# Nine-stage stack of gated FFNs and linear, sparse and latent attention mixers

A Trainium2 kernel in Tile, and a series of changes to it. Each change is traced through the code, then its result is given.

The kernel runs nine stages over 256 tokens of width 1024, held as two row tiles: gated FFNs, and the mixers `mixer_gla`, `mixer_dsa` and `mixer_mla`. Weights arrive by DMA, are mostly split by ScalarE and VectorE into high and low parts, and are multiplied into PSUM banks, many of them through `mm3` in three matmuls per product. The stage `m0` builds its 128 by 128 score blocks `S8` from a base level and six levels in `LEVELS`; `prepare_decay` makes the decay factors, `prepare_queries` fills the rotating `qb` buffers, `prepare_level` fills the keys in `kz`, and `level` multiplies the two and places the result in `S8` under a mask. Tiles take their slots from pools by tag, in the order of their first writes. Reads and writes of one tile are ordered as the code writes them, while other ready work may move.

## The inputs

The reference program's inputs, by name, type and shape:

~~~text
x: float32 [1, 256, 1024]
positions: int32 [1, 256]
ffn1_norm: float32 [2, 1024]
ffn1_wi: float32 [2, 1024, 5632]
ffn1_wo: float32 [2, 2816, 1024]
mix_norm: float32 [2, 1024]
ffn2_norm: float32 [2, 1024]
ffn2_wi: float32 [2, 1024, 5632]
ffn2_wo: float32 [2, 2816, 1024]
even_w_in: float32 [1, 1024, 2064]
gla_gate_w: float32 [1, 16, 256]
gla_gate_b: float32 [1, 256]
gla_out_norm: float32 [1, 512]
pool_w: float32 [1, 4, 128, 128]
pool_scale: float32 [1, 512]
even_w_out: float32 [1, 1024, 1024]
odd_w_in: float32 [1, 1024, 1860]
odd_w_out: float32 [1, 1024, 1024]
final_norm: float32 [1024]
positions_2: int32 [1, 256]
ffn1_norm_2: float32 [1, 1024]
ffn1_w_gate_2: float32 [1, 1024, 2816]
ffn1_w_up_2: float32 [1, 1024, 2816]
ffn1_w_down_2: float32 [1, 2816, 1024]
mix_norm_2: float32 [1, 1024]
w_in_2: float32 [1, 1024, 3944]
mla_q_lat_norm_2: float32 [1, 192]
mla_w_qb_2: float32 [1, 192, 768]
mla_kv_lat_norm_2: float32 [1, 128]
mla_w_kvb_2: float32 [1, 128, 1024]
mla_q_nope_gain_2: float32 [1, 64]
mla_q_rope_gain_2: float32 [1, 32]
mla_k_nope_gain_2: float32 [1, 64]
mla_k_rope_gain_2: float32 [1, 32]
fox_q_gain_2: float32 [1, 64]
fox_k_gain_2: float32 [1, 64]
fox_b_f_2: float32 [1, 8]
w_branch_mla_2: float32 [1, 512, 1024]
w_branch_fox_2: float32 [1, 512, 1024]
b_gate_2: float32 [1, 2, 1024]
w_o_2: float32 [1, 1024, 1024]
ffn2_norm_2: float32 [1, 1024]
ffn2_w_gate_2: float32 [1, 1024, 2816]
ffn2_w_up_2: float32 [1, 1024, 2816]
ffn2_w_down_2: float32 [1, 2816, 1024]
~~~

## The kernel

This version passes the check below. Parts that the changes do not touch are left out, as marked.

~~~python
from contextlib import ExitStack
import numpy as np
import concourse.bass as bass
import concourse.tile as tile
from concourse import mybir
from concourse._compat import with_exitstack
F32 = mybir.dt.float32
F32R = mybir.dt.float32r
I32 = mybir.dt.int32
AF = mybir.ActivationFunctionType
ALU = mybir.AluOpType
AX = mybir.AxisListType
PSUM = bass.MemoryType.PSUM
P = 128
D = 1024
KD = 8
NT = 2
NFU = 22
PAIRS = (0, 1, 10)
HALF = 512
EPS = 1e-6
PIECE = 512
NEG = -1e30
TAKEN = -3e38
BEHIND = {("m2", "gate"): 1, ("m0", "o"): 3, ("m1", "o"): 2}
ALL_STAGES = ("f0", "m0", "f1", "f2", "m1", "f3", "f4", "m2", "f5")
GAIN_ROW = {s: i for i, s in enumerate(ALL_STAGES)}
FINAL_ROW = 9
LEVELS = (128, 64, 32, 16, 8, 4)
EV_U = 388
EV_COLS = 4 * EV_U
IDX_A = 324
MLA_A = 360
WINDOWS = (2, 4, 8, 16)
C_IDENT, C_TRI, C_CAUS, C_INV = 0, 128, 256, 512
C_COLS = 592
M_BAND, M_LEVEL, M_BASE = 0, 1536, 1920
M_COLS = 2048
E_POOLW, E_GB, E_PS = 0, 512, 514
R_ROWS = (192, 128, 32, 32, 8)
def block_plan(stages):
    plan = []
    for s in stages:
# ... lines 44 to 60 left out
        elif s == "m1":
# ... lines 62 to 66 left out
            for j in range(4):
                plan.append(((s, "o", j), 2048))
        else:
            for kh in range(2):
                plan.append(((s, "a", 0, kh), 4 * MLA_A))
# ... lines 72 to 85 left out
def macaron_kernel(ctx, tc, stages, x, wstream, gains, consts, mconsts, pos, e_small, e_gw, e_on,
# ... lines 87 to 91 left out
    V = nc.vector
# ... lines 93 to 97 left out
    cst = ctx.enter_context(tc.tile_pool(name="cst", bufs=1))
    rawp = ctx.enter_context(tc.tile_pool(name="raw", bufs=3))
    wp = ctx.enter_context(tc.tile_pool(name="w", bufs=4))
    xtp = ctx.enter_context(tc.tile_pool(name="xt", bufs=2))
    gp = ctx.enter_context(tc.tile_pool(name="gain", bufs=1))
    tmp = ctx.enter_context(tc.tile_pool(name="tmp", bufs=2))
    psA = ctx.enter_context(tc.tile_pool(name="psA", bufs=4, space=PSUM))
    psG = ctx.enter_context(tc.tile_pool(name="psG", bufs=2, space=PSUM))
    psT = ctx.enter_context(tc.tile_pool(name="psT", bufs=2, space=PSUM))
    uid = [0]
    def T(pool, cols, tag, dt=F32, parts=P, bufs=None):
        uid[0] += 1
        shape = [parts] + (list(cols) if isinstance(cols, (list, tuple)) else [cols])
        kw = {} if bufs is None else {"bufs": bufs}
        return pool.tile(shape, dt, tag=tag, name=f"{tag}_{uid[0]}", **kw)
    def bank(pool):
        return T(pool, HALF, {id(psA): "acc", id(psG): "g", id(psT): "t"}[id(pool)])
    wcache = {}
    def W(key, pool=None):
# ... lines 117 to 124 left out
        with ExitStack() as order:
            for m in marks[-1 - behind] if behind else ():
                order.enter_context(tc.issue_after(m))
            split_block(key, off, n, step, hi, lo, pool)
# ... lines 129 to 131 left out
    def front():
        want = {mybir.EngineType.Activation, mybir.EngineType.DVE}
        found = []
        for i in reversed(nc.cur_bb.bb.instructions):
            if i.engine in want:
                want.discard(i.engine)
                found.append(i)
                if not want:
                    break
        return found
    def split_block(key, off, n, step, hi, lo, pool):
        src = wstream[off:off + P * n].rearrange("(p n) -> p n", p=P)
        for s in range(2):
            raw = T(pool, 1024, "raw", bufs=4) if pool else T(rawp, 1024, "raw")
            nc.sync.dma_start(raw[:, :step], src[:, s * step:(s + 1) * step])
            for c0 in range(0, step, PIECE):
                c1 = min(step, c0 + PIECE)
                sl = slice(s * step + c0, s * step + c1)
                last["hi"] = nc.scalar.copy(hi[:, sl], raw[:, c0:c1])
                last["lo"] = V.tensor_tensor(lo[:, sl], raw[:, c0:c1], hi[:, sl].bitcast(F32), op=ALU.subtract)
    def W3(key, k, n):
        hi, lo = W(key)
        return (hi[:, :k * n].rearrange("p (k n) -> p k n", n=n),
                lo[:, :k * n].rearrange("p (k n) -> p k n", n=n))
    def mm3(o_, ah, al, bh, bl, first, last):
        mm(o_, lhsT=ah, rhs=bh, start=first, stop=False)
        mm(o_, lhsT=ah, rhs=bl, start=False, stop=False)
        mm(o_, lhsT=al, rhs=bh, start=False, stop=last)
    def split_to(hi, lo, src):
        last["split"] = nc.scalar.copy(hi, src)
        V.tensor_tensor(lo, src, hi.bitcast(F32), op=ALU.subtract)
    last = {}
    def tsl(t):
        return slice(t * P, (t + 1) * P)
# ... lines 166 to 172 left out
    def load_gain(row, pool=None, tag="gain"):
        g = T(pool or gp, D, tag)
        nc.scalar.dma_start(g, gains[row].partition_broadcast(P))
        return g
    def rsqrt_of(ms, n, tag):
        rs = T(tmp, n, tag)
        nc.gpsimd.tensor_tensor(rs, ms, nhalf[:, :n], op=ALU.pow)
        return rs
    def inv_rms(t):
        ss = T(tmp, 2, "ss")
        for s in range(2):
            sq = T(tmp, HALF, "sq", bufs=1)
            act(sq, h[t][:, s * HALF:(s + 1) * HALF], AF.Square, scale=1.0 / 32.0,
                accum_out=ss[:, s:s + 1])
        ms = T(tmp, 1, "ms")
        V.scalar_tensor_tensor(ms, ss[:, 0:1], EPS, ss[:, 1:2], op0=ALU.add, op1=ALU.add)
        return rsqrt_of(ms, 1, "rs")
    def transpose_split(src, hi, lo, n):
        pt = bank(psT)
        for k in range(n):
            pe_t(pt[:, k * P:(k + 1) * P], src[:, k * P:(k + 1) * P], ident)
        split_to(hi, lo, pt[:, :n * P].rearrange("p (k n) -> p k n", n=P))
    def norm_to(t, gain, xt):
        rs = inv_rms(t)
        xns = []
        for s in range(2):
            sl = slice(s * HALF, (s + 1) * HALF)
            xns.append(T(tmp, HALF, "xn"))
            last["xn"] = V.scalar_tensor_tensor(xns[s], h[t][:, sl], rs, gain[:, sl], op0=ALU.mult, op1=ALU.mult)
        return Turns([lambda s=s: to_xt(xns[s], xt, t, s) for s in range(2)])
    def to_xt(xn, xt, t, s):
        transpose_split(xn, xt[0][:, 4 * s:4 * s + 4, tsl(t)], xt[1][:, 4 * s:4 * s + 4, tsl(t)], 4)
    def new_xt():
        both = T(xtp, [KD, 2, NT * P], "xt", F32R)
        return both[:, :, 0], both[:, :, 1], both.rearrange("p k a n -> p k (a n)")
    nexts, late, tail = {}, [], []
    class Turns:
        def __init__(self, parts):
            self.parts = list(parts)
        def one(self):
            if self.parts:
                self.parts.pop(0)()
        def __call__(self):
            while self.parts:
                self.one()
    def finish():
        if tail:
            tail.pop()()
    def finish_at(*at):
        turns = tail.pop() if tail else None
        return lambda k: turns.one() if turns and k in at else None
    def prepare(si):
        if si < len(stages):
            st = stages[si]
            nexts[si] = {"gain": load_gain(GAIN_ROW[st]), "xt": None}
    def xt_of(si):
        if nexts[si]["xt"] is None:
            nexts[si]["xt"] = new_xt()
        return nexts[si]["xt"]
    def after(si, t, acc, scale):
# ... lines 233 to 246 left out
        for n in range(2):
            sl = slice(n * HALF, (n + 1) * HALF)
            if scale is None:
                V.tensor_tensor(h[t][:, sl], acc[n], h[t][:, sl], op=ALU.add)
            else:
                V.scalar_tensor_tensor(h[t][:, sl], acc[n], scale, h[t][:, sl], op0=ALU.mult, op1=ALU.add)
            if final:
# ... lines 254 to 269 left out
            def settle():
                act(h[t], h[t], AF.Copy, scale=rs[:, 0:1])
                nc.gpsimd.tensor_tensor(h[t], h[t], final, op=ALU.mult)
# ... lines 273 to 277 left out
    def proj(dst, key, n, xt, t, hook=None):
        for kh in range(2):
            wh, wl = W3(key + (kh,), 4, n)
            for k in range(4):
                kk = 4 * kh + k
                if hook:
                    hook(kk)
                mm3(dst, xt[0][:, kk, tsl(t)], xt[1][:, kk, tsl(t)], wh[:, k], wl[:, k], kk == 0, kk == 7)
# ... lines 286 to 297 left out
    def bc(ap, axis, shape):
        return ap.unsqueeze(axis).to_broadcast(shape)
    def start(pool):
# ... lines 301 to 315 left out
        def stir(n):
            for _ in range(n):
                keep(mm(spare, lhsT=idle[:, :P], rhs=idle, start=True, stop=True))
# ... lines 319 to 323 left out
        for kh in range(2):
# ... lines 325 to 328 left out
            for s in range(2):
                raw = T(pool, 1024, "raw", bufs=4) if kh else T(rawp, 1024, "raw")
                step = 1024 if kh else PIECE
                for c in range(0, 1024, step):
                    nc.sync.dma_start(raw[:, c:c + step], src[:, s * 1024 + c:s * 1024 + c + step])
                for c in range(2):
                    raws[kh, 2 * s + c] = raw[:, c * PIECE:(c + 1) * PIECE]
        def w_hi(kh, i):
            hi = wcache[stages[0], "gp", 0, kh][0]
            keep(nc.scalar.copy(hi[:, i * PIECE:(i + 1) * PIECE], raws[kh, i]))
        def w_lo(kh, i, eng=V):
            hi, lo = [z[:, i * PIECE:(i + 1) * PIECE] for z in wcache[stages[0], "gp", 0, kh]]
            keep(eng.tensor_tensor(lo, raws[kh, i], hi.bitcast(F32), op=ALU.subtract))
        def x_n(t, s):
            xn[t, s] = T(pool, HALF, "xns", bufs=4)
            keep(V.scalar_tensor_tensor(xn[t, s], h[t][:, half[s]], rs[t], gb[s], op0=ALU.mult, op1=ALU.mult))
        def x_tr(t, s):
            pt[t, s] = bank(psT)
            for k in range(4):
                keep(pe_t(pt[t, s][:, tsl(k)], xn[t, s][:, tsl(k)], ident))
        def x_part(t, s):
            to = [z[:, 4 * s:4 * s + 4, tsl(t)] for z in xt_of(0)[:2]]
            return to, pt[t, s].rearrange("p (k n) -> p k n", n=P)
        def x_hi(t, s):
            (hi, lo), src_ = x_part(t, s)
            keep(nc.scalar.copy(hi, src_))
        def x_lo(t, s):
            (hi, lo), src_ = x_part(t, s)
            keep(V.tensor_tensor(lo, src_, hi.bitcast(F32), op=ALU.subtract))
        def x_rs(t):
            ss = T(tmp, 2, "ss")
            keep(act(T(tmp, HALF, "sq", bufs=1), h[t][:, half[0]], AF.Square, scale=1.0 / 32.0,
                     accum_out=ss[:, 0:1]))
            keep(V.tensor_tensor_reduce(out=T(pool, HALF, "sqv"), in0=h[t][:, half[1]], in1=h[t][:, half[1]],
                                        scale=1.0 / D, scalar=0.0, op0=ALU.mult, op1=ALU.add,
                                        accum_out=ss[:, 1:2]))
            ms = T(tmp, 1, "ms")
            keep(V.scalar_tensor_tensor(ms, ss[:, 0:1], EPS, ss[:, 1:2], op0=ALU.add, op1=ALU.add))
            rs.append(rsqrt_of(ms, 1, "rs"))
# ... lines 368 to 403 left out
    def ffn(si):
# ... lines 405 to 408 left out
        fp = ctx2.enter_context(tc.tile_pool(name=f"ffn{si}", bufs=2, reuse_waits="tile"))
# ... lines 410 to 412 left out
        def glu(ps_g, ps_u, n):
            th = T(fp, 256, "th")
            act(th[:, :n], ps_g, AF.Tanh, scale=0.5)
            sg = T(fp, 256, "sg")
            V.scalar_tensor_tensor(sg[:, :n], th[:, :n], 1.0, ps_g, op0=ALU.add, op1=ALU.mult)
            hu = T(fp, 256, "hu", bufs=3)
            V.scalar_tensor_tensor(hu[:, :n], sg[:, :n], 0.5, ps_u, op0=ALU.mult, op1=ALU.mult)
            return hu
        def hid(p):
            if p not in hh:
                hh[p] = [T(fp, [2, NT * P], f"hid{a}", F32R, bufs=3) for a in "hl"]
            return hh[p]
# ... lines 425 to 442 left out
        def g_tr(p, t):
            hu = pend.pop((p, t))
            pt = bank(psT)
            for m in range(2):
                pe_t(pt[:, tsl(m)], hu[:, tsl(m)], ident)
            hi, lo = hid(p)
            split_to(hi[:, :, tsl(t)], lo[:, :, tsl(t)], pt[:, :256].rearrange("p (m n) -> p m n", n=P))
# ... lines 450 to 457 left out
                    mm(ps[:, :256], lhsT=wl[:, k, tsl(m)], rhs=xt[0][:, k], start=False, stop=k == 7)
                half = T(fp, 256, "half")
                nc.scalar.copy(half, ps[:, 256:])
                gu.append(T(fp, 256, f"gu{m}"))
                V.tensor_tensor(gu[m], ps[:, :256], half, op=ALU.add)
            hu = glu(gu[0], gu[1], 256)
            hi, lo = hid(u // 2)
            split_to(hi[:, u % 2], lo[:, u % 2], hu)
        def down(u, t, half=(0, 1)):
            if t not in acc:
                acc[t] = [bank(psA) for _ in range(2)]
            wh, wl = W3((st, "d", u // 2), 2, D)
            a, b = [z[:, u % 2, tsl(t)] for z in hh[u // 2]]
            for n in half:
                sl = slice(n * HALF, (n + 1) * HALF)
                mm3(acc[t][n], a, b, wh[:, u % 2, sl], wl[:, u % 2, sl], cnt[t, n] == 0, cnt[t, n] == NFU - 1)
                cnt[t, n] += 1
        if si == 0:
            begin = start(fp)
            for p in range(2):
                for kh in range(2):
                    if p == 0:
                        next(begin)
                        if kh:
                            with ExitStack() as order:
                                for m in front():
                                    order.enter_context(tc.issue_after(m))
                                W((st, "gp", 1, 0), fp)
                    for t in range(NT):
                        g_as(p, t, parts=(kh,))
                        if p and kh == 0:
                            g_tr(0, t)
                        if p and kh and t == 0:
                            with ExitStack() as order:
                                for m in front():
                                    order.enter_context(tc.issue_after(m))
                                W((st, "d", 0))
                        if p == 0 and kh and t == 0:
                            with ExitStack() as order:
                                for m in front():
                                    order.enter_context(tc.issue_after(m))
                                W((st, "gp", 1, 1))
            g_tr(1, 0)
            with ExitStack() as order:
                for m in front():
                    order.enter_context(tc.issue_after(m))
                prepare(1)
        else:
            seq = ((0, 0), (1, 0), (0, 1), (1, 1))
            for i, pt_ in enumerate(seq):
                g_as(*pt_, finish_at(2, 5) if i == 1 else lambda k: None)
                if i:
                    g_tr(*seq[i - 1])
        down(0, 0)
        down(1, 0)
        g_tr(1, 1)
        down(0, 1)
        down(1, 1)
        c = PAIRS[-1]
        a, b = 2 * c, 2 * c + 1
        for u in range(4, a):
            g_ws(u)
            if u == 8:
                with ExitStack() as order:
                    for m in front():
                        order.enter_context(tc.issue_after(m))
                    while late:
                        late.pop(0)()
                    if st == "f1":
                        rotary_tables()
            down(u - 2, 0)
            down(u - 2, 1)
        down(a - 2, 0)
        g_as(c, 0)
        down(a - 1, 0)
        g_as(c, 1, lambda k: g_tr(c, 0) if k == 2 else None, (0,))
        if si + 1 == len(stages):
            g_as(c, 1, parts=(1,))
            down(a, 0)
            down(b, 0)
            after(si, 0, acc[0], 0.5)
            for n in range(2):
                for u in (a - 2, a - 1, a, b):
                    if u == a and n == 0:
                        g_tr(c, 1)
                    down(u, 1, (n,))
            after(si, 1, acc[1], 0.5)
            return
        down(a, 0)
        down(b, 0)
        fin = after(si, 0, acc[0], 0.5)
        g_as(c, 1, parts=(1,))
        down(a - 2, 1)
        down(a - 1, 1)
        g_tr(c, 1)
        fin()
        down(a, 1)
        down(b, 1)
        tail.append(after(si, 1, acc[1], 0.5))
    def mixer_gla(si):
        st = stages[si]
        xt = xt_of(si)
        prepare(si + 1)
        sp = ctx2.enter_context(tc.tile_pool(name="gla", bufs=1, reuse_waits="tile"))
        mc = T(sp, M_COLS, "mc")
        nc.scalar.dma_start(mc, mconsts)
        es = T(sp, E_PS + 4, "es")
        nc.scalar.dma_start(es, e_small)
        gw = T(sp, 256, "gw", parts=16)
        nc.scalar.dma_start(gw, e_gw)
        on = T(sp, HALF, "on")
        nc.scalar.dma_start(on, e_on.partition_broadcast(P))
        pj = [T(sp, EV_COLS, f"pj{t}") for t in range(NT)]
        uu = [p[:, 16:16 + HALF] for p in pj]
        vv = [p[:, 528:528 + HALF] for p in pj]
        gg = [p[:, 1040:1040 + HALF] for p in pj]
        def unit(u, t, hook=None):
            ps = bank(psG)
            proj(ps[:, :EV_U], (st, "p", u), EV_U, xt, t, hook)
            dst = pj[t][:, u * EV_U:(u + 1) * EV_U]
            nc.scalar.copy(dst, ps[:, :EV_U])
        qk = [T(sp, HALF, f"qk{j}") for j in range(2)]
        def qk_unit(j):
            wh, wl = W3((st, "qk", j), 8, 256)
            ps = bank(psG)
            for m in range(2):
                for k in range(KD):
                    mm3(ps[:, m * 256:(m + 1) * 256], wh[:, k, tsl(m)], wl[:, k, tsl(m)],
                        xt[0][:, k], xt[1][:, k], k == 0, k == 7)
            act(qk[j], ps, AF.Copy, scale=(0.125, 1.0)[j])
        unit(0, 0)
        unit(1, 0, finish_at(3, 5))
        unit(0, 1)
        pt = bank(psT)
        for t in range(NT):
            pe_t(pt[:16, tsl(t)], pj[t][:, :16], ident)
        aT = T(sp, 256, "aT", parts=16)
        V.tensor_copy(aT, pt[:16, :256])
        zp = bank(psT)
        for m in range(2):
            mm(zp[:, m * 256:(m + 1) * 256], lhsT=gw[:, tsl(m)], rhs=aT, start=True, stop=True)
        az = T(sp, HALF, "az")
        mn = T(sp, HALF, "mn")
        for m in range(2):
            sl = slice(m * 256, (m + 1) * 256)
            gb = es[:, E_GB + m:E_GB + m + 1]
            act(az[:, sl], zp[:, sl], AF.Abs, bias=gb)
            V.tensor_scalar(mn[:, sl], zp[:, sl], gb, 0.0, op0=ALU.add, op1=ALU.min)
        act(az, az, AF.Exp, scale=-1.0)
        act(az, az, AF.Ln, bias=1.0)
        V.tensor_tensor(mn, mn, az, op=ALU.subtract)
        ones = T(sp, P, "ones")
        nc.gpsimd.memset(ones, 1.0)
        bb = T(sp, HALF, "bb")
        for c in range(4):
            V.tensor_tensor_scan(bb[:, tsl(c)], ones, mn[:, tsl(c)], 0.0, op0=ALU.mult, op1=ALU.add)
        S = T(sp, 2 * HALF, "S")
        nc.gpsimd.memset(S, 0.0)
        S8 = S.rearrange("p (e i) -> p e i", i=P)
        halves = (slice(0, 64), slice(64, P))
        def cleared(tag, cols=HALF):
            z = T(sp, cols, tag)
            nc.gpsimd.memset(z, 0.0)
            return z
        qb = [cleared(f"qb{i}") for i in range(3)]
        kz = [cleared(f"kz{i}") for i in range(2)]
        qb0 = cleared("qbb", 2 * HALF)
        dqs, dks = [], []
        def prepare_decay(li):
            hf = LEVELS[li] // 2
            bl = bb.rearrange("p (n c s) -> p n c s", c=2, s=hf)
            ref = bl[:, :, 0, hf - 1:hf].to_broadcast([P, HALF // (2 * hf), hf])
            for z, a, b in ((dqs, bl[:, :, 1], ref), (dks, ref, bl[:, :, 0])):
                d = T(sp, 256, "dq", bufs=3) if z is dqs else T(sp, 256, f"dk{li}")
                V.tensor_tensor(d.rearrange("p (n s) -> p n s", s=hf), a, b, op=ALU.subtract)
                act(d, d, AF.Exp, scale=1.0 / 16.0)
                z.append(d)
        b4 = bb.rearrange("p (n c) -> p n c", c=2)
        d2 = T(sp, 256, "dq", bufs=3)
        V.tensor_tensor(d2, b4[:, :, 1], b4[:, :, 0], op=ALU.subtract)
        V.tensor_scalar(d2, d2, -960.0, None, op0=ALU.max)
        e2 = T(sp, HALF, "az")
        act(e2[:, :256], d2, AF.Exp, scale=1.0 / 16.0)
        act(e2[:, 256:], d2, AF.Exp, scale=-1.0 / 16.0)
        unit(1, 1)
        qk_unit(0)
        for par, r in enumerate(halves):
            dst = qb0.rearrange("p (c e n d) -> p c e n d", c=4, e=2, d=2)[r, :, par]
            src = qk[0].rearrange("p (c n d) -> p c n d", c=4, d=2)[r]
            nc.gpsimd.tensor_copy(dst[:, :, :, 0], src[:, :, :, 0])
            V.tensor_tensor(dst[:, :, :, 1], src[:, :, :, 1],
                            e2[:, :256].rearrange("p (c n) -> p c n", c=4)[r], op=ALU.mult)
        def prepare_queries(li):
            hf, n1 = LEVELS[li] // 2, P // LEVELS[li]
            for par, r in enumerate(halves):
                V.tensor_tensor(
                    qb[li % 3].rearrange("p (c e n s) -> p c e n s", c=4, e=2, s=hf)[r, :, par],
                    qk[0].rearrange("p (c n d s) -> p c n d s", c=4, n=n1, d=2)[r, :, :, 1],
                    dqs[li].rearrange("p (c n s) -> p c n s", c=4, n=n1)[r], op=ALU.mult)
        for li in range(len(LEVELS)):
            prepare_decay(li)
            if li < 3:
                prepare_queries(li)
        qk_unit(1)
        kd0 = T(sp, HALF, "kd0")
        o2 = kd0.rearrange("p (n c) -> p n c", c=2)
        s2 = qk[1].rearrange("p (n c) -> p n c", c=2)
        nc.gpsimd.tensor_copy(o2[:, :, 0], s2[:, :, 0])
        V.tensor_tensor(o2[:, :, 1], s2[:, :, 1], e2[:, 256:], op=ALU.mult)
        def base_level():
            for t in range(NT):
                ps = bank(psA)
                for m in range(2):
                    c = m * NT + t
                    mm(ps[:, m * 256:(m + 1) * 256], lhsT=kd0[:, tsl(c)], rhs=qb0[:, c * 256:(c + 1) * 256],
                       start=True, stop=True)
                V.copy_predicated(S8[:, 4 * t:4 * t + 4], bc(mc[:, M_BASE:M_BASE + P].bitcast(I32), 1, [P, 4, P]),
                                  ps.rearrange("p (e i) -> p e i", i=P))
        levels = {}
        def prepare_level(li):
            hf = LEVELS[li] // 2
            kd = kz[li % 2]
            k4 = [z.rearrange("p (n c s) -> p n c s", c=2, s=hf)[:, :, 0] for z in (kd, qk[1])]
            V.tensor_tensor(k4[0], k4[1], dks[li].rearrange("p (n s) -> p n s", s=hf), op=ALU.mult)
            levels[li] = (kd, qb[li % 3], hf)
        def level(li):
            kd, qd, hf = levels.pop(li)
            ps = bank(psA)
            for t in range(NT):
                for m in range(2):
                    c = m * NT + t
                    mm(ps[:, (t * 2 + m) * P:(t * 2 + m + 1) * P], lhsT=kd[:, tsl(c)], rhs=qd[:, tsl(c)],
                       start=True, stop=True)
            msk = mc[:, M_LEVEL + 64 * li:M_LEVEL + 64 * (li + 1)].bitcast(I32)
            V.copy_predicated(
                S8.rearrange("p e (n c s) -> p e n c s", c=2, s=hf)[:, :, :, 1],
                bc(msk, 1, [P, 8, 64]).rearrange("p e (n s) -> p e n s", s=hf),
                ps.rearrange("p (e n s) -> p e n s", e=8, s=hf))
        mix = new_xt()
        pTs = [T(sp, HALF, "mn"), T(sp, HALF, "pT")]
        def pool_window(g2):
            ps = bank(psG)
            for gi in range(2):
                g = 2 * g2 + gi
                bands = [mc[:, M_BAND + (3 * g + i) * P:M_BAND + (3 * g + i + 1) * P] for i in range(3)]
                base = gi * 256
                mm(ps[:, base:base + P], lhsT=uu[0][:, tsl(g)], rhs=bands[0], start=True, stop=True)
                mm(ps[:, base + P:base + 256], lhsT=uu[1][:, tsl(g)], rhs=bands[1], start=True, stop=False)
                mm(ps[:, base + P:base + 256], lhsT=uu[0][:, tsl(g)], rhs=bands[2], start=False, stop=True)
            nc.scalar.copy(pTs[g2], ps)
        def pool_mix(g2):
            ps = bank(psG)
            for gi in range(2):
                g = 2 * g2 + gi
                mm(ps[:, gi * 256:(gi + 1) * 256], lhsT=es[:, E_POOLW + g * P:E_POOLW + (g + 1) * P],
                   rhs=pTs[g2][:, gi * 256:(gi + 1) * 256], start=True, stop=True)
            for gi in range(2):
                g = 2 * g2 + gi
                src = ps[:, gi * 256:(gi + 1) * 256]
                sc = es[:, E_PS + g:E_PS + g + 1]
                act(mix[0][:, 4 + g], src, AF.Copy, scale=sc)
                V.scalar_tensor_tensor(mix[1][:, 4 + g], src, sc, mix[0][:, 4 + g].bitcast(F32),
                                       op0=ALU.mult, op1=ALU.subtract)
        prepare_level(0)
        unit(2, 0)
        base_level()
        level(0)
        prepare_queries(3)
        prepare_level(1)
        prepare_level(2)
        pool_window(0)
        unit(2, 1)
        level(1)
        prepare_queries(4)
        prepare_level(3)
        level(2)
        prepare_queries(5)
        prepare_level(4)
        pool_mix(0)
        unit(3, 0)
        level(3)
        prepare_level(5)
        pool_window(1)
        level(4)
        level(5)
        unit(3, 1)
        pool_mix(1)
        gn = []
        for t in range(NT):
            th = T(sp, HALF, "gth")
            act(th, gg[t], AF.Tanh, scale=0.5)
            V.scalar_tensor_tensor(th, th, 1.0, gg[t], op0=ALU.add, op1=ALU.mult)
            V.scalar_tensor_tensor(gg[t], th, 0.5, on, op0=ALU.mult, op1=ALU.mult)
            gn.append(gg[t])
        def gla_out(t):
            ps = bank(psG)
            for m in range(2):
                if t:
                    ml = slice(m * 256, (m + 1) * 256)
                    mm(ps[:, ml], lhsT=qe[:, tsl(m)], rhs=S1[:, ml], start=True, stop=False)
                for hd in (2 * m, 2 * m + 1):
                    mm(ps[:, tsl(hd)], lhsT=S8[:, 4 * t + hd], rhs=vv[t][:, tsl(hd)], start=t == 0,
                       stop=t == 0 or hd % 2 == 1)
            sq = T(sp, HALF, "gth")
            act(sq, ps, AF.Square, scale=P ** -0.5)
            ss = T(sp, 4, "gss", bufs=2)
            V.tensor_reduce(ss, sq.rearrange("p (e d) -> p e d", d=P), axis=AX.X, op=ALU.add)
            V.tensor_scalar(ss, ss, EPS, None, op0=ALU.add)
            rs = rsqrt_of(ss, 4, "grs")
            y = T(sp, HALF, "gy", bufs=2)
            for hd in range(4):
                V.scalar_tensor_tensor(y[:, tsl(hd)], ps[:, tsl(hd)], rs[:, hd:hd + 1], gn[t][:, tsl(hd)],
                                       op0=ALU.mult, op1=ALU.mult)
            return lambda: transpose_split(y, mix[0][:, 0:4, tsl(t)], mix[1][:, 0:4, tsl(t)], 4)
        fin0 = gla_out(0)
        b3 = bb.rearrange("p (m t i) -> p m t i", m=2, t=NT)
        q3 = qk[0].rearrange("p (m t i) -> p m t i", m=2, t=NT)
        k3 = qk[1].rearrange("p (m t i) -> p m t i", m=2, t=NT)
        kd1 = T(sp, 256, "dk0")
        kd1v = kd1.rearrange("p (m i) -> p m i", m=2)
        V.tensor_tensor(kd1v, b3[:, :, 0, P - 1:P].to_broadcast([P, 2, P]), b3[:, :, 0], op=ALU.subtract)
        act(kd1, kd1, AF.Exp, scale=1.0 / 16.0)
        V.tensor_tensor(kd1v, kd1v, k3[:, :, 0], op=ALU.mult)
        pt = bank(psT)
        for m in range(2):
            pe_t(pt[:, tsl(m)], kd1[:, tsl(m)], ident)
        kdT = T(sp, 256, "dk2")
        nc.scalar.copy(kdT, pt[:, :256])
        sps = bank(psT)
        S1 = T(sp, HALF, "S1")
        nc.gpsimd.memset(S1, 0.0)
        for m in range(2):
            ml = slice(m * 256, (m + 1) * 256)
            mm(sps[:, ml], lhsT=kdT[:, tsl(m)], rhs=vv[0][:, ml], start=True, stop=True)
        for par in range(2):
            r = slice(par * 64, par * 64 + 64)
            nc.scalar.copy(S1.rearrange("p (m e d) -> p m e d", m=2, e=2)[r, :, par],
                           sps.rearrange("p (m e d) -> p m e d", m=2, e=2)[r, :, par])
        qe = T(sp, 256, "qe")
        qev = qe.rearrange("p (m i) -> p m i", m=2)
        act(qev, b3[:, :, 1], AF.Exp, scale=1.0 / 16.0)
        V.tensor_tensor(qev, qev, q3[:, :, 1], op=ALU.mult)
        fin1 = gla_out(1)
        acc = [[bank(psA) for _ in range(2)] for _ in range(NT)]
        out_proj(acc[0], mix, 0, st, (2, 3), True, False)
        fin0()
        out_proj(acc[1], mix, 1, st, (2, 3), True, False)
        fin1()
        out_proj(acc[0], mix, 0, st, (0, 1), False, True)
        fin = after(si, 0, acc[0], None)
        out_proj(acc[1], mix, 1, st, (0, 1), False, True, lambda j, k: fin.one() if (j, k) == (1, 1) else None)
        fin()
        tail.append(after(si, 1, acc[1], None))
    rot = {}
    def rotary_tables():
        pi = T(cst, 4, "posi", I32)
        nc.scalar.dma_start(pi, pos)
        pf = T(cst, 4, "posf")
        V.tensor_copy(pf, pi)
        n = 2 * 64 + 2 * 16
        tabs = T(cst, [2, n], "tabs")
        magic = 12582912.0
        i2pi = 0.15915494309189535
        c1, c2, c3 = 6.28125, 0.0019350051879882812, 3.019916050561733e-07
        half_pi = 1.5707963267948966
        with tc.tile_pool(name="rot", bufs=1, reuse_waits="tile") as rp:
            ang = T(rp, n, "ang")
            for s in range(2):
                w, i0, base = ((64, 0, 0), (16, 64, 128))[s]
                for t in range(NT):
                    V.tensor_scalar(ang[:, base + t * w:base + (t + 1) * w], cc[:, C_INV + i0:C_INV + i0 + w],
                                    pf[:, 2 * s + t:2 * s + t + 1], None, op0=ALU.mult)
            for j in range(2):
                kk = T(rp, n, f"kk{j}")
                if j == 0:
                    V.tensor_scalar(kk, ang, i2pi, 0.25, op0=ALU.mult, op1=ALU.add)
                    V.tensor_scalar(kk, kk, magic, None, op0=ALU.add)
                else:
                    V.tensor_scalar(kk, ang, i2pi, magic, op0=ALU.mult, op1=ALU.add)
                V.tensor_scalar(kk, kk, magic, None, op0=ALU.subtract)
                rr = T(rp, n, f"rr{j}")
                V.scalar_tensor_tensor(rr, kk, -c1, ang, op0=ALU.mult, op1=ALU.add)
                V.scalar_tensor_tensor(rr, kk, -c2, rr, op0=ALU.mult, op1=ALU.add)
                V.scalar_tensor_tensor(rr, kk, -c3, rr, op0=ALU.mult, op1=ALU.add)
                if j == 0:
                    V.tensor_scalar(rr, rr, half_pi, None, op0=ALU.add)
                V.tensor_scalar(rr, rr, 3.1415925, -3.1415925, op0=ALU.min, op1=ALU.max)
                act(tabs[:, j], rr, AF.Sin)
        for t in range(NT):
            rot["att", t] = [tabs[:, j, t * 64:(t + 1) * 64] for j in range(2)]
            rot["idx", t] = [tabs[:, j, t * 64:(t + 1) * 64:2] for j in range(2)]
            rot["mla", t] = [tabs[:, j, 128 + t * 16:128 + (t + 1) * 16] for j in range(2)]
    def rope(pool, dst, src, heads, hw, tabs, tag, bufs=1, eng=None):
        eng = eng or V
        shape = [P, heads, 2, hw]
        n = heads * 2 * hw
        both = T(pool, 2 * n, tag, bufs=bufs)
        xcv, xsv = [both[:, j * n:(j + 1) * n].rearrange("p (e c f) -> p e c f", c=2, f=hw) for j in range(2)]
        for tab, z in zip(tabs, (xcv, xsv)):
            tb = tab.unsqueeze(1).unsqueeze(1) if len(tab.shape) == 2 else tab.unsqueeze(1)
            eng.tensor_tensor(z, src, tb.to_broadcast(shape), op=ALU.mult)
        eng.tensor_tensor(dst[:, :, 0], xcv[:, :, 0], xsv[:, :, 1], op=ALU.subtract)
        eng.tensor_tensor(dst[:, :, 1], xcv[:, :, 1], xsv[:, :, 0], op=ALU.add)
    def masked_softmax(pool, ps, mask, n, w, scale, ssum, bufs):
        sm = T(pool, HALF, "sm", bufs=bufs)
        mx = T(pool, 8, "mx", bufs=bufs)
        heads = [sm[:, i * w:(i + 1) * w] for i in range(n)]
# ... lines 865 to 871 left out
    def mixer_dsa(si):
# ... lines 873 to 875 left out
        sp = ctx2.enter_context(tc.tile_pool(name="dsa", bufs=1, reuse_waits="tile"))
# ... lines 877 to 891 left out
            def fin():
                pt = bank(psT)
                for m in range(3):
                    pe_t(pt[:, tsl(m)], r[:, tsl(m)], ident)
                nc.scalar.copy(qiT[t], pt[:, :256])
                nc.scalar.copy(kiT[:, tsl(t)], pt[:, 256:384])
# ... lines 898 to 905 left out
            def fin():
                pt = bank(psT)
                for m in range(2):
                    pe_t(pt[:, tsl(m)], r[:, tsl(m)], ident)
                nc.scalar.copy(kT[:, :, tsl(t)], pt[:, :256].rearrange("p (g n) -> p g n", n=P))
# ... lines 911 to 918 left out
            def fin():
                pt = bank(psT)
                for m in range(4):
                    pe_t(pt[:, tsl(m)], r[:, tsl(m)], ident)
                nc.scalar.copy(qT[t][:, 4 * u:4 * u + 4], pt.rearrange("p (g n) -> p g n", n=P))
            return fin
        def select(t):
# ... lines 926 to 928 left out
            for m in range(2):
                for par in range(2):
                    r = slice(par * 64, par * 64 + 64)
                    mm(both[par][:, m * w:(m + 1) * w], lhsT=qiT[t][r, tsl(m)], rhs=kiT[r, :w], start=True, stop=True)
            for par in range(2):
                act(rl[:, par * HALF:par * HALF + 2 * w], both[par][:, :2 * w], AF.Relu)
            isc = [T(sp, 256, f"isc{t}{i}") for i in range(2)]
            cur = caus[t]
# ... lines 937 to 942 left out
            def rounds(lo, hi):
                for r in range(lo, hi):
                    m = m8[:, 8 * r:8 * r + 8]
                    V.max(out=m, in_=cur)
                    V.match_replace(out=cur, in_to_replace=m, in_values=cur, imm_value=TAKEN)
                if hi == 8:
                    V.tensor_scalar(bias[t], cur, -2e38, NEG, op0=ALU.is_gt, op1=ALU.mult)
                    V.tensor_tensor(bias[t], bias[t], caus[t], op=ALU.add)
# ... lines 951 to 953 left out
        def scores(t, g):
# ... lines 955 to 958 left out
            for b0 in range(0, 4, n):
                ps = bank(psG if t and g else psA)
                for i in range(n):
                    mm(ps[:, i * w:(i + 1) * w], lhsT=qT[t][:, 4 * g + b0 + i], rhs=kT[:, g, :w],
# ... lines 963 to 969 left out
        def values(t, g):
            pts = []
            for s in range(t + 1):
# ... lines 973 to 976 left out
                if s:
                    V.tensor_copy(pT, pt)
                else:
                    nc.scalar.copy(pT, pt)
                pts.append(pT)
# ... lines 982 to 986 left out
        fa0 = unit_a(0)
        fk0 = unit_kv(0, finish_at(5, 6))
        fa0()
        fa1 = unit_a(1)
# ... lines 991 to 1025 left out
    def mixer_mla(si):
# ... lines 1027 to 1029 left out
        sp = ctx2.enter_context(tc.tile_pool(name="mla", bufs=1, reuse_waits="tile"))
# ... lines 1031 to 1045 left out
        def unit_a(t):
            ps = bank(psG)
            proj(ps[:, :MLA_A], (st, "a", 0), MLA_A, xt, t)
            nc.scalar.copy(pa[t], ps[:, :MLA_A])
            V.tensor_tensor(lf[:, 8 * t:8 * t + 8], ps[:, 352:360], row[:, 384:392], op=ALU.add)
# ... lines 1051 to 1079 left out
        def to_channels(src, w, dst, scale):
            for g in range(2):
# ... lines 1082 to 1084 left out
                sv = pt[:w].rearrange("p (e n) -> p e n", n=P)
                if scale is None:
                    V.tensor_copy(dst[:w, 4 * g:4 * g + 4], sv)
                else:
                    act(dst[:w, 4 * g:4 * g + 4], sv, AF.Copy, scale=scale)
        qtabs = {}
# ... lines 1091 to 1097 left out
        def mla_q(t):
# ... lines 1099 to 1116 left out
            G = nc.gpsimd
# ... lines 1118 to 1145 left out
        def scores(br, t, g):
            kw, qT_, kT_, scale = (96, qT, kT, 96 ** -0.5) if br == 0 else (66, fqT, fkT, 0.125)
            w = P * (t + 1)
            n = 4 // (t + 1)
# ... lines 1150 to 1159 left out
        def values(br, t, g):
            v_ = vt if br == 0 else fv
            if g == 0:
                opsd[br, t] = bank(psA)
            ops = opsd[br, t]
            pts = []
            for s in range(t + 1):
# ... lines 1167 to 1170 left out
                if s:
                    V.tensor_copy(pT, pt)
                else:
                    nc.scalar.copy(pT, pt)
                pts.append(pT)
# ... lines 1176 to 1179 left out
        def outputs(br, t):
            ops = opsd[br, t]
            rc = T(sp, 8, "rc", bufs=2)
            V.reciprocal(rc, sums[br, t])
            y = T(sp, HALF, "sqq", bufs=2)
            V.tensor_tensor(y.rearrange("p (e d) -> p e d", d=64), ops.rearrange("p (e d) -> p e d", d=64),
                            bc(rc, 2, [P, 8, 64]), op=ALU.mult)
            return lambda: transpose_split(y, yT[0][:, 4 * br:4 * br + 4, tsl(t)],
                                           yT[1][:, 4 * br:4 * br + 4, tsl(t)], 4)
# ... lines 1189 to 1219 left out
        unit_a(0)
        fox_unit(0, 0, finish_at(5, 6))
        unit_a(1)
        latents(0)
# ... lines 1224 to 1326 left out
    for si, st in enumerate(stages):
        if stages[si:si + 2] == ("f3", "f4"):
            finp = span.enter_context(tc.tile_pool(name="fin", bufs=1, reuse_waits="tile"))
        with ExitStack() as ctx2:
# ... lines 1331 to 1336 left out
            elif st == "m1":
                if not rot:
                    rotary_tables()
                mixer_dsa(si)
            else:
                if not rot:
                    rotary_tables()
# ... lines 1344 to 1346 left out
def shape_constants():
# ... lines 1348 to 1358 left out
    for g, w in enumerate(WINDOWS):
# ... lines 1360 to 1365 left out
        for j, m in enumerate(mats):
            mc[:, M_BAND + (3 * g + j) * P:M_BAND + (3 * g + j + 1) * P] = m
    for li, L in enumerate(LEVELS):
        right = i[(i % L) >= L // 2]
        left = (i % L) < L // 2
        mc[:, M_LEVEL + 64 * li:M_LEVEL + 64 * (li + 1)] = (
            left[:, None] & (i[:, None] // L == right[None, :] // L))
    mc[:, M_BASE:M_BASE + P] = (i[:, None] // 2 == i[None, :] // 2) & (i[:, None] <= i[None, :])
    return cc, mc
def ktiles(w, n):
    return w.reshape(n, P, w.shape[1]).transpose(1, 0, 2)
def arrange(inp, stages):
    a = {k: np.asarray(v) for k, v in inp.items()}
    ffns = {}
    for li in range(2):
        for nm, s in (("ffn1", "f0" if li == 0 else "f2"), ("ffn2", "f1" if li == 0 else "f3")):
            wi = a[nm + "_wi"][li]
            ffns[s] = (wi[:, :2816], wi[:, 2816:], a[nm + "_wo"][li])
    for nm, s in (("ffn1", "f4"), ("ffn2", "f5")):
        ffns[s] = (a[nm + "_w_gate_2"][0], a[nm + "_w_up_2"][0], a[nm + "_w_down_2"][0])
# ... lines 1386 to 1394 left out
    def block(key):
# ... lines 1396 to 1408 left out
        if kind == "a":
            src = idx if s == "m1" else lat
            return ktiles(src[key[3] * 512:(key[3] + 1) * 512], 4)
        if kind == "p":
# ... lines 1413 to 1448 left out
def kernel(**inputs):
# ... lines 1450 to 1453 left out
    for name, v in arrange(inputs, ALL_STAGES).items():
        v = np.ascontiguousarray(v)
        arrays[f"in_{name}_dram"] = v
        args.append(nc.dram_tensor(f"in_{name}_dram", v.shape, mybir.dt.from_np(v.dtype), kind="ExternalInput").ap())
    args.append(nc.dram_tensor("out_0_dram", (NT * P, D), F32, kind="ExternalOutput").ap())
# ... lines 1459 to 1463 left out
~~~

## The check

Each version is built for the chip and then run in the instruction-level simulator with its race detector on. The run must end, and the outputs must be finite and agree with the reference within bounds. A version can fail by a data race (a PSUM bank conflict among them), a semaphore race, a deadlock, NaN or inf, wrong values, a read of memory that it has not written, or a refusal by the build. The simulator fills memory that was never written with NaN and refuses most reads of bytes that still belong to an earlier tile. Tile gives a tile its slot at its first write; tiles of one tag take their slots in the order in which the code first writes them, while other ready work may be reordered; a deadlock over slots is found when the kernel is built.

## Change 1, to the kernel above

~~~diff
--- before.py
+++ after.py
@@ -619,9 +619,9 @@
             z = T(sp, cols, tag)
             nc.gpsimd.memset(z, 0.0)
             return z
-        qb = [cleared(f"qb{i}") for i in range(3)]
+        qb = [cleared(f"qb{i}") for i in range(4)]
         kz = [cleared(f"kz{i}") for i in range(2)]
-        qb0 = cleared("qbb", 2 * HALF)
+        qb0 = cleared("qb0", 2 * HALF)
         dqs, dks = [], []
         def prepare_decay(li):
             hf = LEVELS[li] // 2
@@ -651,12 +651,12 @@
             hf, n1 = LEVELS[li] // 2, P // LEVELS[li]
             for par, r in enumerate(halves):
                 V.tensor_tensor(
-                    qb[li % 3].rearrange("p (c e n s) -> p c e n s", c=4, e=2, s=hf)[r, :, par],
+                    qb[li % 4].rearrange("p (c e n s) -> p c e n s", c=4, e=2, s=hf)[r, :, par],
                     qk[0].rearrange("p (c n d s) -> p c n d s", c=4, n=n1, d=2)[r, :, :, 1],
                     dqs[li].rearrange("p (c n s) -> p c n s", c=4, n=n1)[r], op=ALU.mult)
         for li in range(len(LEVELS)):
             prepare_decay(li)
-            if li < 3:
+            if li < 4:
                 prepare_queries(li)
         qk_unit(1)
         kd0 = T(sp, HALF, "kd0")
@@ -679,7 +679,7 @@
             kd = kz[li % 2]
             k4 = [z.rearrange("p (n c s) -> p n c s", c=2, s=hf)[:, :, 0] for z in (kd, qk[1])]
             V.tensor_tensor(k4[0], k4[1], dks[li].rearrange("p (n s) -> p n s", s=hf), op=ALU.mult)
-            levels[li] = (kd, qb[li % 3], hf)
+            levels[li] = (kd, qb[li % 4], hf)
         def level(li):
             kd, qd, hf = levels.pop(li)
             ps = bank(psA)
@@ -722,16 +722,15 @@
         unit(2, 0)
         base_level()
         level(0)
-        prepare_queries(3)
+        prepare_queries(4)
         prepare_level(1)
         prepare_level(2)
         pool_window(0)
         unit(2, 1)
         level(1)
-        prepare_queries(4)
+        prepare_queries(5)
         prepare_level(3)
         level(2)
-        prepare_queries(5)
         prepare_level(4)
         pool_mix(0)
         unit(3, 0)
~~~

The change widens the `qb` rotation from three buffers to four, retags the `qb0` tile from `"qbb"` to `"qb0"`, prepares level 3's queries in the loop and moves the calls for levels 4 and 5 earlier. Two things are to be checked: whether each `qb[li % 4]` is rewritten only after its earlier level has read it, and whether every tile tagged `"qb0"` can get its slot.

The decay loop fills `qb[0]` to `qb[3]` with levels 0 to 3. `prepare_queries(4)` rewrites `qb[4 % 4]`, which is `qb[0]`, after `level(0)`, and `prepare_queries(5)` rewrites `qb[1]` after `level(1)`. Each rewrite stands after the buffer's earlier reader and before `level(4)` or `level(5)`, so the rotation holds.

`cleared` passes no `bufs`, and the pool `gla` has `bufs=1`, so the tag `"qb0"` has one slot. Two tiles ask for it: `qb[0]`, cleared first, and the tile of `cleared("qb0", 2 * HALF)`. The second tile's memset needs the slot that `qb[0]` holds until its last readers, the matmuls of `level(4)`.

Those matmuls first write a `psA` bank of tag `"acc"`. Tiles of one tag are first written in code order, so the two `"acc"` banks of `base_level()` come before it. Their matmuls read `rhs=qb0[:, c * 256:(c + 1) * 256]`, the second tile. The memset waits for `level(4)`, `level(4)` for `base_level()`, and `base_level()` for the memset: the circle is closed.

Verdict: it deadlocks.

Result: the version deadlocked.

~~~text
DeadlockException: Deadlock detected!
Tile qb0_424_2194 (needed by I-2195, InstMemset from kernel.py::620) is waiting for a slot of tag 'qb0' of pool 'gla' (bufs=1); all of that tag's slots are held by qb0_418_2182.
Tile gain_543_2933 (needed by I-2934, InstDMACopy from kernel.py::175) is waiting for a slot of tag 'gain' of pool 'gain' (bufs=1); all of that tag's slots are held by gain_380_1991.
Tile dk2_495_2686 (needed by I-2687, InstTensorCopy from kernel.py::784) is waiting for a slot of tag 'dk2' of pool 'gla' (bufs=1); all of that tag's slots are held by dk2_438_2315.
Tile raw_548_2947 (needed by I-2948, InstDMACopy from kernel.py::146) is waiting for a slot of tag 'raw' of pool 'raw' (bufs=3); all of that tag's slots are held by raw_524_2839, raw_525_2845, raw_547_2941.
[cut]
~~~

## Change 2, to the kernel above

~~~diff
--- before.py
+++ after.py
@@ -656,7 +656,7 @@
                     dqs[li].rearrange("p (c n s) -> p c n s", c=4, n=n1)[r], op=ALU.mult)
         for li in range(len(LEVELS)):
             prepare_decay(li)
-            if li < 3:
+            if li < 4:
                 prepare_queries(li)
         qk_unit(1)
         kd0 = T(sp, HALF, "kd0")
~~~

The change raises the bound in the decay loop so that `prepare_queries(3)` also runs there, and keeps the later call after `level(0)`. Two things are to be checked: whether `dqs[3]` still holds its `"dq"` slot at the later `prepare_queries(3)`, and whether `qb[0]` holds level 0's queries when the matmuls of `level(0)` read it.

The tag `"dq"` has 3 slots, first written in the order `d2`, `dqs[0]` to `dqs[5]`. `dqs[3]` is now read by two `prepare_queries(3)` calls, so it keeps its slot until the call after `level(0)`. `dqs[4]` and `dqs[5]` need two more slots. `prepare_queries(1)` and `prepare_queries(2)` have read `dqs[1]` and `dqs[2]` for the last time earlier in the loop, so the three tiles fit and the later call finds its factors.

`prepare_queries(li)` writes `qb[li % 3]`, and 3 % 3 is 0. In the loop `prepare_queries(0)` fills `qb[0]`, and `prepare_queries(3)` then overwrites the same rows and columns, before `level(0)` is reached. Column j of a 64-column group should hold token 64 + j for level 0, where `hf` is 64. With `hf` 8 it holds token 16 * (j // 8) + 8 + j % 8, scaled by `dqs[3]`.

`level(0)` multiplies these by the level 0 keys in `kz[0]` and places them in `S8` as tokens 64 to 127. The later repeat serves only `level(3)`. `gla_out` reads finite but wrong scores.

Verdict: it gives wrong values.

Result: the version gave wrong values.

~~~text
output 0 (1, 256, 1024): relative error 8.166e-01 (under 2e-2 is asked for); farthest at (0, 194, 470): -50.413509368896484 for 93.85820770263672
~~~

## Change 3, to the kernel above

~~~diff
--- before.py
+++ after.py
@@ -585,8 +585,7 @@
                     mm3(ps[:, m * 256:(m + 1) * 256], wh[:, k, tsl(m)], wl[:, k, tsl(m)],
                         xt[0][:, k], xt[1][:, k], k == 0, k == 7)
             act(qk[j], ps, AF.Copy, scale=(0.125, 1.0)[j])
-        unit(0, 0)
-        unit(1, 0, finish_at(3, 5))
+        unit(0, 0, finish_at(6, 7))
         unit(0, 1)
         pt = bank(psT)
         for t in range(NT):
~~~

The change removes the call `unit(1, 0, finish_at(3, 5))` and passes `finish_at(6, 7)` to `unit(0, 0)` instead. Two things are to be checked: whether the pending turns have all written their part of `xt` before `unit(0, 1)` reads it, and whether every column of `pj[0]` read through `uu[0]`, `vv[0]` and `gg[0]` has been written.

`finish_at` pops the pending `Turns`, and its hook calls `turns.one()` at each listed `kk`. The `Turns` of `norm_to` has two parts, and `finish_at(6, 7)` makes two calls, as `finish_at(3, 5)` did. `proj` runs the hook for `kk` 0 to 7, so both fall inside `unit(0, 0)`, which reads `xt` only at `tsl(0)`. `unit(0, 1)` stands after them, so this place holds.

`unit(u, t)` copies into `pj[t][:, u * EV_U:(u + 1) * EV_U]` with `EV_U` 388. For `pj[0]` the calls left are units 0, 2 and 3, which write columns 0:388, 776:1164 and 1164:1552. Columns 388:776 have no writer. `uu[0]` is columns 16:528 and `vv[0]` is 528:1040, so both reach into the gap; `gg[0]` starts at 1040 and is whole.

In `pool_window(1)` the matmul with g = 2 reads `uu[0][:, tsl(g)]`, columns 272:400, of which 388:400 were never written. Those bytes of `gla` still belong to an earlier tile, from a stage pool that `ctx2` has closed, and the read is refused. A chip would multiply stale data there.

Verdict: it reads memory that it has not written, or goes out of bounds.

Result: the version read memory that it had not written, or went out of bounds.

~~~text
RuntimeError: Attempt to read data for sbuf tensor pj0_385_2004 (id: 333) accessed memory that's potentially conflicting with
  - raw_42_230 (line 112, id: 38)
~~~

## Change 4, to the kernel above

~~~diff
--- before.py
+++ after.py
@@ -628,12 +628,12 @@
             bl = bb.rearrange("p (n c s) -> p n c s", c=2, s=hf)
             ref = bl[:, :, 0, hf - 1:hf].to_broadcast([P, HALF // (2 * hf), hf])
             for z, a, b in ((dqs, bl[:, :, 1], ref), (dks, ref, bl[:, :, 0])):
-                d = T(sp, 256, "dq", bufs=3) if z is dqs else T(sp, 256, f"dk{li}")
+                d = T(sp, 256, "dq", bufs=2) if z is dqs else T(sp, 256, f"dk{li}")
                 V.tensor_tensor(d.rearrange("p (n s) -> p n s", s=hf), a, b, op=ALU.subtract)
                 act(d, d, AF.Exp, scale=1.0 / 16.0)
                 z.append(d)
         b4 = bb.rearrange("p (n c) -> p n c", c=2)
-        d2 = T(sp, 256, "dq", bufs=3)
+        d2 = T(sp, 256, "d2")
         V.tensor_tensor(d2, b4[:, :, 1], b4[:, :, 0], op=ALU.subtract)
         V.tensor_scalar(d2, d2, -960.0, None, op0=ALU.max)
         e2 = T(sp, HALF, "az")
~~~

The change cuts the `"dq"` tag from three slots to two and gives `d2` a tag of its own. Two things are to be checked: whether `prepare_queries(3)`, the last reader of `dqs[3]`, can run without waiting on the first write of `dqs[5]`, and whether `d2` keeps its slot until both `Exp` activations into `e2` have read it.

The tag `"dq"` has 2 slots for `dqs[0]` to `dqs[5]`. `dqs[2]`, `dqs[3]` and `dqs[4]` take the slots of `dqs[0]`, `dqs[1]` and `dqs[2]`, whose readers `prepare_queries(0)` to `prepare_queries(2)` stand earlier in the loop. `dqs[5]` needs the slot of `dqs[3]`, freed by `prepare_queries(3)`, which stands later.

That call needs `qk[0]`, `dqs[3]` and the end of `level(0)`'s reads of `qb[0]`. `level(0)` needs `kz[0]`, made from `dks[0]` and `qk[1]`, and an `"acc"` bank behind those of `base_level()`, which reads `kd0` and `qb0`. None of these reads `dqs[5]`, and `dks[5]` has its own tag `"dk5"`. Ready work may pass the waiting subtraction, so `prepare_queries(3)` runs, the slot is freed, and `dqs[5]` is written ahead of `prepare_queries(5)`, which reads it.

`d2` is the only tile of tag `"d2"` in `gla`. No other tile can claim its slot, so it keeps it through the clamp and both `Exp` activations into `e2`. Its 1 KiB per partition equals the `"dq"` slot removed, so the pool does not grow.

Verdict: it passes the check.

Result: the version passed the check.

## Change 5, to the kernel above

~~~diff
--- before.py
+++ after.py
@@ -722,7 +722,7 @@
         unit(2, 0)
         base_level()
         level(0)
-        prepare_queries(3)
+        prepare_queries(4)
         prepare_level(1)
         prepare_level(2)
         pool_window(0)
~~~

The change replaces the call `prepare_queries(3)` after `level(0)` with `prepare_queries(4)`, and leaves the later `prepare_queries(4)` in place. Two things are to be checked: whether `qb[1]` holds level 1's queries when `level(1)` reads it, and whether `qb[0]` holds level 3's queries when `level(3)` reads it.

`prepare_queries(li)` writes `qb[li % 3]`, and 4 % 3 is 1. The loop has put level 1's queries in `qb[1]`. The new call stands after `level(0)` and before `level(1)`, and it overwrites the same rows and columns with level 4's queries. `prepare_level(1)` then records `(kd, qb[1], hf)` with `hf` 32. Column 0 of a group should hold token 32 and now holds token 4, scaled by `dqs[4]`. `level(1)` multiplies it by the level 1 keys in `kz[1]` and places the product in `S8` as token 32. This is the first wrong read.

`qb[0]` was filled by `prepare_queries(0)` in the loop, and the only call with `li` 3 has gone. `level(3)` reads `qb[3 % 3]`, which still holds level 0's queries, so a second level is wrong as well.

Nothing stops the run: `dqs[3]` gives its slot up after its own `Exp`, and every buffer read has been written. `mn` is a log-sigmoid, so the level decays are at most 1 and the products are finite. `gla_out` takes wrong scores from `S8`.

Verdict: it gives wrong values.

Result: the version gave wrong values.

~~~text
output 0 (1, 256, 1024): relative error 1.053e+00 (under 2e-2 is asked for); farthest at (0, 11, 152): 73.35397338867188 for -69.96604919433594
~~~

## Change 6, to the kernel above

~~~diff
--- before.py
+++ after.py
@@ -619,9 +619,9 @@
             z = T(sp, cols, tag)
             nc.gpsimd.memset(z, 0.0)
             return z
-        qb = [cleared(f"qb{i}") for i in range(3)]
+        qb = [cleared(f"qb{i}") for i in range(4)]
         kz = [cleared(f"kz{i}") for i in range(2)]
-        qb0 = cleared("qbb", 2 * HALF)
+        qb0 = cleared("qb0", 2 * HALF)
         dqs, dks = [], []
         def prepare_decay(li):
             hf = LEVELS[li] // 2
@@ -651,12 +651,12 @@
             hf, n1 = LEVELS[li] // 2, P // LEVELS[li]
             for par, r in enumerate(halves):
                 V.tensor_tensor(
-                    qb[li % 3].rearrange("p (c e n s) -> p c e n s", c=4, e=2, s=hf)[r, :, par],
+                    qb[li % 4].rearrange("p (c e n s) -> p c e n s", c=4, e=2, s=hf)[r, :, par],
                     qk[0].rearrange("p (c n d s) -> p c n d s", c=4, n=n1, d=2)[r, :, :, 1],
                     dqs[li].rearrange("p (c n s) -> p c n s", c=4, n=n1)[r], op=ALU.mult)
         for li in range(len(LEVELS)):
             prepare_decay(li)
-            if li < 3:
+            if li < 4:
                 prepare_queries(li)
         qk_unit(1)
         kd0 = T(sp, HALF, "kd0")
@@ -679,7 +679,7 @@
             kd = kz[li % 2]
             k4 = [z.rearrange("p (n c s) -> p n c s", c=2, s=hf)[:, :, 0] for z in (kd, qk[1])]
             V.tensor_tensor(k4[0], k4[1], dks[li].rearrange("p (n s) -> p n s", s=hf), op=ALU.mult)
-            levels[li] = (kd, qb[li % 3], hf)
+            levels[li] = (kd, qb[li % 4], hf)
         def level(li):
             kd, qd, hf = levels.pop(li)
             ps = bank(psA)
@@ -722,7 +722,7 @@
         unit(2, 0)
         base_level()
         level(0)
-        prepare_queries(3)
+        prepare_queries(4)
         prepare_level(1)
         prepare_level(2)
         pool_window(0)
~~~

The change widens the `qb` rotation to four buffers, retags the `qb0` tile from `"qbb"` to `"qb0"`, prepares level 3's queries in the loop and calls `prepare_queries(4)` after `level(0)` as well as after `level(1)`. Two things are to be checked: whether every tile tagged `"qb0"` can get its slot, and whether each level finds its own queries in `qb[li % 4]`.

`T(sp, cols, tag)` in `cleared` gives no `bufs`, and `gla` is opened with `bufs=1`, so each tag has one slot. The list over `range(4)` gives `qb[0]` the tag `"qb0"`, and its memset takes that slot. `cleared("qb0", 2 * HALF)` asks for the same slot, so its memset waits until `qb[0]` has been read for the last time.

Level 4 also uses `qb[4 % 4]`, so that last reader is the set of matmuls in `level(4)`. They first write a bank of tag `"acc"`, and in code order the two `"acc"` banks of `base_level()` are first written before it. The matmuls there take `rhs=qb0[:, c * 256:(c + 1) * 256]`, which exists only after the waiting memset. One slot, two tiles, and the holder's last reader stands behind the waiter's reader: the build cannot place the second tile.

As for the queries, `qb[0]` to `qb[3]` get levels 0 to 3 in the loop, both `prepare_queries(4)` calls follow `level(0)`, and `prepare_queries(5)` follows `level(1)`. That rotation is sound, but the circle over the slot is met first.

Verdict: it deadlocks.

Result: the version deadlocked.

~~~text
DeadlockException: Deadlock detected!
Tile qb0_424_2194 (needed by I-2195, InstMemset from kernel.py::620) is waiting for a slot of tag 'qb0' of pool 'gla' (bufs=1); all of that tag's slots are held by qb0_418_2182.
Tile gain_543_2935 (needed by I-2936, InstDMACopy from kernel.py::175) is waiting for a slot of tag 'gain' of pool 'gain' (bufs=1); all of that tag's slots are held by gain_380_1991.
Tile dk2_495_2688 (needed by I-2689, InstTensorCopy from kernel.py::785) is waiting for a slot of tag 'dk2' of pool 'gla' (bufs=1); all of that tag's slots are held by dk2_438_2315.
Tile raw_548_2949 (needed by I-2950, InstDMACopy from kernel.py::146) is waiting for a slot of tag 'raw' of pool 'raw' (bufs=3); all of that tag's slots are held by raw_524_2841, raw_525_2847, raw_547_2943.
[cut]
~~~
